# Rework of the kernel's tail: last expert's down projection, its scatter into the residual, and the final output stores for columns 1024 to 2047

A Trainium2 kernel in Tile, reviewed for correctness before it was run.

## The reference

~~~python
import math
import jax, jax.numpy as jnp
from jax import lax
import numpy as np
D_MODEL = 2048
BATCH = 1
SEQ = 256
DEPTH = 1
D_SSM = 1024
SSM_GROUP = 16
N_SSM_GROUPS = D_SSM // SSM_GROUP
SSM_STATE = 64
DT_MIN = 1e-3
DT_MAX = 1e-1
N_HEADS = 8
HEAD_DIM = 128
D_ATT = N_HEADS * HEAD_DIM
Q_BLOCK = 128
N_BRANCHES = 2
D_IN_PROJ = D_SSM + 3 * D_ATT + N_BRANCHES * D_MODEL
N_EXPERT_GROUPS = 4
EXPERTS_PER_GROUP = 8
N_EXPERTS = N_EXPERT_GROUPS * EXPERTS_PER_GROUP
TOP_K_IN_GROUP = 2
D_FF_EXPERT = 512
EPS = 1e-6
kernel_name = "hybrid_s5_stickbreaking_hmoe_block"
def rms_norm(x, g):
    x32 = x.astype(jnp.float32)
    y = x32 * lax.rsqrt(jnp.mean(x32 * x32, axis=-1, keepdims=True) + EPS)
    return (y * g.astype(jnp.float32)).astype(x.dtype)
def _cmul(ar, ai, br, bi):
    return ar * br - ai * bi, ar * bi + ai * br
def s5_mixer(u, lambda_re, lambda_im, log_dt, b_re, b_im, c_re, c_im, d_skip, w_glu):
    bsz, seq_len, _ = u.shape
    u32 = u.astype(jnp.float32).reshape(bsz, seq_len, N_SSM_GROUPS, SSM_GROUP)
    dt = jnp.exp(log_dt.astype(jnp.float32))[:, None]
    lr = lambda_re.astype(jnp.float32)
    li = lambda_im.astype(jnp.float32)
    mag = jnp.exp(lr * dt)
    abar_re, abar_im = mag * jnp.cos(li * dt), mag * jnp.sin(li * dt)
    nr, ni = abar_re - 1.0, abar_im
    den = lr * lr + li * li
    coef_re = (nr * lr + ni * li) / den
    coef_im = (ni * lr - nr * li) / den
    bbar_re, bbar_im = _cmul(coef_re[..., None], coef_im[..., None],
                             b_re.astype(jnp.float32), b_im.astype(jnp.float32))
    bu_re = jnp.einsum('blgh,gph->blgp', u32, bbar_re)
    bu_im = jnp.einsum('blgh,gph->blgp', u32, bbar_im)
    a_re = jnp.broadcast_to(abar_re, (1, seq_len, N_SSM_GROUPS, SSM_STATE))
    a_im = jnp.broadcast_to(abar_im, (1, seq_len, N_SSM_GROUPS, SSM_STATE))
    def combine(left, right):
        a1r, a1i, b1r, b1i = left
        a2r, a2i, b2r, b2i = right
        ar, ai = _cmul(a2r, a2i, a1r, a1i)
        br, bi = _cmul(a2r, a2i, b1r, b1i)
        return ar, ai, br + b2r, bi + b2i
    _, _, xs_re, xs_im = lax.associative_scan(combine, (a_re, a_im, bu_re, bu_im), axis=1)
    y = (jnp.einsum('blgp,ghp->blgh', xs_re, c_re.astype(jnp.float32))
         - jnp.einsum('blgp,ghp->blgh', xs_im, c_im.astype(jnp.float32))
         + d_skip.astype(jnp.float32).reshape(N_SSM_GROUPS, SSM_GROUP) * u32)
    y = y.reshape(bsz, seq_len, D_SSM)
    z = jax.nn.gelu(y)
    out = z * jax.nn.sigmoid(z @ w_glu.astype(jnp.float32))
    return out.astype(u.dtype)
def stick_breaking_attention(q, k, v):
    seq_len = q.shape[1]
    scale = HEAD_DIM ** -0.5
    outs = []
    for blk in range(seq_len // Q_BLOCK):
        q0 = blk * Q_BLOCK
        kl = q0 + Q_BLOCK
        qb, kb, vb = q[:, q0:kl], k[:, :kl], v[:, :kl]
        z = jnp.einsum('bqhd,bkhd->bhqk', qb, kb).astype(jnp.float32) * scale
        q_pos = q0 + jnp.arange(Q_BLOCK)[:, None]
        k_pos = jnp.arange(kl)[None, :]
        causal = k_pos < q_pos
        log_1m_beta = jnp.where(causal, jax.nn.log_sigmoid(-z), 0.0)
        log_tail = lax.cumsum(log_1m_beta, axis=3, reverse=True) - log_1m_beta
        weights = jnp.where(causal, jnp.exp(jax.nn.log_sigmoid(z) + log_tail), 0.0)
        outs.append(jnp.einsum('bhqk,bkhd->bqhd', weights.astype(vb.dtype), vb))
    return jnp.concatenate(outs, axis=1)
def hierarchical_moe(h, rg_w, rg_b, re_w, re_b, w_gate, w_up, w_down):
    bsz, seq_len, d = h.shape
    t = h.reshape(-1, d)
    n_tok = t.shape[0]
    g_prob = jax.nn.softmax((t @ rg_w + rg_b).astype(jnp.float32), axis=-1)
    g_top, g_idx = lax.top_k(g_prob, 1)
    e_logits = (t @ re_w + re_b).astype(jnp.float32).reshape(n_tok, N_EXPERT_GROUPS, EXPERTS_PER_GROUP)
    e_logits = e_logits[jnp.arange(n_tok), g_idx[:, 0]]
    e_prob = jax.nn.softmax(e_logits, axis=-1)
    e_top, e_idx = lax.top_k(e_prob, TOP_K_IN_GROUP)
    e_top = e_top / jnp.sum(e_top, axis=-1, keepdims=True)
    expert_id = g_idx * EXPERTS_PER_GROUP + e_idx
    gate = g_top * e_top
    combine = jnp.sum(jax.nn.one_hot(expert_id, N_EXPERTS, dtype=jnp.float32) * gate[..., None], axis=1)
    combine = combine.astype(t.dtype)
    out = jnp.zeros_like(t)
    for e in range(N_EXPERTS):
        hid = jax.nn.silu(t @ w_gate[e]) * (t @ w_up[e])
        out = out + combine[:, e:e + 1] * (hid @ w_down[e])
    return out.reshape(bsz, seq_len, d)
def setup_inputs(seed: int = 0) -> dict:
    key = jax.random.key(seed)
    ks = jax.random.split(key, 26)
    f32 = jnp.float32
    nrm = lambda k, shape, s: jax.random.normal(k, shape, f32) * s
    G, P, H = N_SSM_GROUPS, SSM_STATE, SSM_GROUP
    x = jax.random.normal(ks[0], (BATCH, SEQ, D_MODEL), f32)
    attn_norm_g = 1.0 + nrm(ks[1], (DEPTH, D_MODEL), 0.02)
    w_in = nrm(ks[2], (DEPTH, D_MODEL, D_IN_PROJ), D_MODEL ** -0.5)
    lambda_re = -0.5 + nrm(ks[3], (DEPTH, G, P), 0.01)
    lambda_im = jnp.pi * jnp.arange(P, dtype=f32)[None, None, :] + nrm(ks[4], (DEPTH, G, P), 0.01)
    log_dt = jax.random.uniform(ks[5], (DEPTH, G), f32, math.log(DT_MIN), math.log(DT_MAX))
    ssm_b_re = nrm(ks[6], (DEPTH, G, P, H), (2.0 * H) ** -0.5)
    ssm_b_im = nrm(ks[7], (DEPTH, G, P, H), (2.0 * H) ** -0.5)
    ssm_c_re = nrm(ks[8], (DEPTH, G, H, P), 0.5 ** 0.5)
    ssm_c_im = nrm(ks[9], (DEPTH, G, H, P), 0.5 ** 0.5)
    ssm_d = nrm(ks[10], (DEPTH, D_SSM), 1.0)
    w_glu = nrm(ks[11], (DEPTH, D_SSM, D_SSM), D_SSM ** -0.5)
    q_norm_g = 1.0 + nrm(ks[12], (DEPTH, HEAD_DIM), 0.02)
    k_norm_g = 1.0 + nrm(ks[13], (DEPTH, HEAD_DIM), 0.02)
    w_branch_ssm = nrm(ks[14], (DEPTH, D_SSM, D_MODEL), D_SSM ** -0.5)
    w_branch_att = nrm(ks[15], (DEPTH, D_ATT, D_MODEL), D_ATT ** -0.5)
    w_out = nrm(ks[16], (DEPTH, D_MODEL, D_MODEL), D_MODEL ** -0.5)
    ffn_norm_g = 1.0 + nrm(ks[17], (DEPTH, D_MODEL), 0.02)
    router_group_w = nrm(ks[18], (DEPTH, D_MODEL, N_EXPERT_GROUPS), D_MODEL ** -0.5)
    router_group_b = nrm(ks[19], (DEPTH, N_EXPERT_GROUPS), 0.01)
    router_expert_w = nrm(ks[20], (DEPTH, D_MODEL, N_EXPERTS), D_MODEL ** -0.5)
    router_expert_b = nrm(ks[21], (DEPTH, N_EXPERTS), 0.01)
    expert_w_gate = nrm(ks[22], (DEPTH, N_EXPERTS, D_MODEL, D_FF_EXPERT), D_MODEL ** -0.5)
    expert_w_up = nrm(ks[23], (DEPTH, N_EXPERTS, D_MODEL, D_FF_EXPERT), D_MODEL ** -0.5)
    expert_w_down = nrm(ks[24], (DEPTH, N_EXPERTS, D_FF_EXPERT, D_MODEL), D_FF_EXPERT ** -0.5)
    return {"x": x, "attn_norm_g": attn_norm_g, "w_in": w_in,
            "lambda_re": lambda_re, "lambda_im": lambda_im, "log_dt": log_dt,
            "ssm_b_re": ssm_b_re, "ssm_b_im": ssm_b_im, "ssm_c_re": ssm_c_re, "ssm_c_im": ssm_c_im,
            "ssm_d": ssm_d, "w_glu": w_glu, "q_norm_g": q_norm_g, "k_norm_g": k_norm_g,
            "w_branch_ssm": w_branch_ssm, "w_branch_att": w_branch_att, "w_out": w_out,
            "ffn_norm_g": ffn_norm_g, "router_group_w": router_group_w, "router_group_b": router_group_b,
            "router_expert_w": router_expert_w, "router_expert_b": router_expert_b,
            "expert_w_gate": expert_w_gate, "expert_w_up": expert_w_up, "expert_w_down": expert_w_down}
def reference(x, attn_norm_g, w_in, lambda_re, lambda_im, log_dt, ssm_b_re, ssm_b_im,
              ssm_c_re, ssm_c_im, ssm_d, w_glu, q_norm_g, k_norm_g, w_branch_ssm,
              w_branch_att, w_out, ffn_norm_g, router_group_w, router_group_b,
              router_expert_w, router_expert_b, expert_w_gate, expert_w_up, expert_w_down):
    bsz, seq_len, _ = x.shape
    splits = [D_SSM, D_SSM + D_ATT, D_SSM + 2 * D_ATT, D_SSM + 3 * D_ATT,
              D_SSM + 3 * D_ATT + D_MODEL]
    for l in range(DEPTH):
        h = rms_norm(x, attn_norm_g[l])
        proj = h @ w_in[l]
        u_ssm, q, k, v, gate_ssm, gate_att = jnp.split(proj, splits, axis=-1)
        y_ssm = s5_mixer(u_ssm, lambda_re[l], lambda_im[l], log_dt[l], ssm_b_re[l], ssm_b_im[l],
                         ssm_c_re[l], ssm_c_im[l], ssm_d[l], w_glu[l])
        q = rms_norm(q.reshape(bsz, seq_len, N_HEADS, HEAD_DIM), q_norm_g[l])
        k = rms_norm(k.reshape(bsz, seq_len, N_HEADS, HEAD_DIM), k_norm_g[l])
        v = v.reshape(bsz, seq_len, N_HEADS, HEAD_DIM)
        y_att = stick_breaking_attention(q, k, v).reshape(bsz, seq_len, D_ATT)
        merged = (jax.nn.sigmoid(gate_ssm) * (y_ssm @ w_branch_ssm[l])
                  + jax.nn.sigmoid(gate_att) * (y_att @ w_branch_att[l]))
        x = x + merged @ w_out[l]
        h2 = rms_norm(x, ffn_norm_g[l])
        x = x + hierarchical_moe(h2, router_group_w[l], router_group_b[l], router_expert_w[l],
                                 router_expert_b[l], expert_w_gate[l], expert_w_up[l], expert_w_down[l])
    return x
_drawn_inputs = setup_inputs
def setup_inputs(seed=0):
    import zlib
    import numpy as np
    out = dict(_drawn_inputs(seed))
    spreads = {}
    factors = {'attn_norm_g': 3.106,
     'lambda_re': 64.0,
     'q_norm_g': 8.0,
     'k_norm_g': 3.713,
     'router_group_b': 19.966,
     'router_expert_b': 26.851,
     'ffn_norm_g': 6.036}
    for name, (base, spread) in spreads.items():
        noise = np.random.default_rng([zlib.crc32(name.encode()), seed]).standard_normal(out[name].shape)
        drawn = base * np.exp(spread * noise) if base else spread * noise
        out[name] = __import__('jax').numpy.asarray(drawn.astype(out[name].dtype))
    for name, factor in factors.items():
        out[name] = (out[name] * factor).astype(out[name].dtype)
    return out
~~~

## The kernel before

This version passed the check below.

Parts that the change does not touch are left out, as marked.

~~~python
import math
from contextlib import ExitStack
import concourse.bass as bass
import concourse.tile as tile
from concourse import mybir
from concourse._compat import with_exitstack
from concourse.masks import make_identity
F32 = mybir.dt.float32
F32R = mybir.dt.float32r
I32 = mybir.dt.int32
AF = mybir.ActivationFunctionType
OP = mybir.AluOpType
AX = mybir.AxisListType
PSUM = bass.MemoryType.PSUM
P = 128
T = 256
D = 2048
EPS = 1e-6
NE = 32
CAP = 32
BIG = 1.0e4
U_LATE = (2, 1)
SHORT = 0.1
D_MERGE = 1
D_X2 = 2
D_ROUTE = 3
# ... lines 27 to 29 left out
U_TR = 3
W0 = 22
SIN_AT = 13
HOLD = 8
X2_AT = 24
TAILB = (24, 24, 0, 0)
LSPLIT = 512
NEG = -1.0e30
MAGIC = 12582912.0
WARM = (36, 8)
# ... lines 40 to 70 left out
def hybrid_block(ctx, tc, A, out):
# ... lines 72 to 77 left out
    U = {i: ctx.enter_context(tc.tile_pool(name=f"u{i}", bufs=1)) for i in range(11) if i != 6}
    def unit(i, shape, dt, name):
        return U[i].tile(shape, dt, name=name, tag="u")
    def slot(h, shape, dt, name):
        return hp.tile(shape, dt, name=name, tag=f"h{h}")
    cp = ctx.enter_context(tc.tile_pool(name="cp", bufs=1))
    wctx = ExitStack()
    cq = wctx.enter_context(tc.tile_pool(name="cq", bufs=1))
    wp = wctx.enter_context(tc.tile_pool(name="wp", bufs=3))
    hp = wctx.enter_context(tc.tile_pool(name="hp", bufs=1))
    pacc = ctx.enter_context(tc.tile_pool(name="pacc", bufs=4, space=PSUM))
    pbg = ctx.enter_context(tc.tile_pool(name="pbg", bufs=2, space=PSUM))
    ctx.enter_context(tc.manual_schedule())
    def acc_tile(name="acc"):
        return pacc.tile([P, 512], F32, name=name, tag="acc")
    def bg_tile(k):
        return pbg.tile([P, 512], F32, name="bg" + "ab"[k], tag="bg" + "ab"[k])
# ... lines 95 to 99 left out
    def dma(i):
# ... lines 101 to 103 left out
        raw_t[i] = wp.tile([P, 2, 512], F32, name="raw", tag="raw")
        sp.dma_start(raw_t[i], src[:, 2 * s:2 * s + 2, :])
    def split(i):
# ... lines 107 to 109 left out
        h = wp.tile([P, 2, 512], F32R, name="wh", tag="wh")
        l = wp.tile([P, 2, 512], F32R, name="wl", tag="wl")
# ... lines 112 to 117 left out
    g1 = cq.tile([P, 16], F32, name="g1")
    small = cq.tile([P, 3, 32], F32, name="lamdt")
    cq.tile([P, 88], F32, name="level")
    dsk = cq.tile([P, 16], F32, name="dsk")
    qkg = cq.tile([P, 2], F32, name="qkg")
    g2 = cp.tile([P, 16], F32, name="g2")
    wrg = cq.tile([P, 16, 36], F32, name="wrg")
    rbias = cp.tile([P, 36], F32, name="rbias")
    ones = cp.tile([P, P], F32, name="ones")
    vec.memset(ones, 1.0)
    tiny = cq.tile([P, 1], F32, name="tiny")
    act.activation(tiny, ones[:, 0:1], AF.Copy)
    ident = cp.tile([P, P], F32, name="ident")
    make_identity(nc, ident)
    uge = cq.tile([P, P], F32, name="uge")
    pool.affine_select(out=uge, in_=ones, pattern=[[-1, P]], compare_op=OP.is_ge, fill=0.0,
                       base=0, channel_multiplier=1)
    ult = cp.tile([P, P], F32, name="ult")
    pool.affine_select(out=ult, in_=ones, pattern=[[1, P]], compare_op=OP.is_gt, fill=0.0,
                       base=0, channel_multiplier=-1)
    nmask = cq.tile([P, P], F32, name="nmask")
# ... lines 139 to 141 left out
    dmask = cq.tile([P, 32], F32, name="dmask")
# ... lines 143 to 146 left out
    iota = cp.tile([P, 32], F32, name="iota")
    pool.iota(iota, pattern=[[1, 32]], base=0, channel_multiplier=0, allow_small_or_imprecise_dtypes=True)
    eidx = cp.tile([P, 1], F32, name="eidx")
    pool.iota(eidx, pattern=[[1, 1]], base=0, channel_multiplier=1, allow_small_or_imprecise_dtypes=True)
    iotan = cp.tile([P, 32], F32, name="iotan")
    vec.tensor_scalar(iotan, iota, -BIG, None, op0=OP.add)
    desc = cp.tile([P, 8], F32, name="desc")
# ... lines 154 to 161 left out
    rstd = cq.tile([P, 2], F32, name="rstd")
    rstdp = cq.tile([P, 2], F32, name="rstdp")
# ... lines 164 to 167 left out
    prog = {"step": 0}
    def b_orient(src, nk, lh, ll, fin, flag=None, par=False):
        st = {}
        def begin():
# ... lines 172 to 222 left out
    S = {}
# ... lines 224 to 238 left out
    def gate_fin(which, n):
        def f(a):
            if n == 0:
                need("qkT" if which == 1 else "att")
                S["gate", which] = unit(3 if which == 1 else 4, [P, 2, D], F32, f"gate{which}")
            for t in range(2):
                act.activation(S["gate", which][:, t, 512 * n:512 * n + 512], a[t], AF.Sigmoid,
# ... lines 246 to 249 left out
    YA = {}
    def att_fin(n):
        def f(a):
            c = slice(512 * n, 512 * n + 512)
            for t in range(2):
                g = S["gate", 1][:, t, c]
# ... lines 256 to 261 left out
    def glu_fin(n):
        def f(a):
# ... lines 264 to 270 left out
            for m in range(0, 4, 2):
                b = slice(4 * n + m, 4 * n + m + 2)
                act.copy(S["ys"][0][:, b], uT[:, b])
                vec.tensor_tensor(S["ys"][1][:, b], uT[:, b], S["ys"][0][:, b], op=OP.subtract)
        return f
    for n in range(2):
        a_orient(A["wglu"][n], 8, lambda k: S["z"][0][:, k], lambda k: S["z"][1][:, k], glu_fin(n), acc4, "z")
    def ssm_fin(n):
        def f(a):
            c = slice(512 * n, 512 * n + 512)
            if n == 0:
                S["m"] = [unit(j, [P, 2, 8, T], F32R, f"m{j}") for j in (1, 0)]
# ... lines 283 to 290 left out
    def merge_tr(n, t):
        ps = bg_tile(t)
        for i in range(4):
            k = 4 * n + i
            pe.transpose(ps[:, P * i:P * i + P], S["gate", 1][:, t, P * k:P * k + P], ident)
        tt = slice(P * t, P * t + P)
        pv = ps.rearrange("p (i c) -> p i c", i=4)
        ks = slice(4 * (n % 2), 4 * (n % 2) + 4)
        m = S["m"][n // 2]
        act.copy(m[:, 0, ks, tt], pv)
        vec.tensor_tensor(m[:, 1, ks, tt], pv, m[:, 0, ks, tt], op=OP.subtract)
    for n in range(4):
        b_orient(A["wbs"][n], 8, lambda k: S["ys"][0][:, k], lambda k: S["ys"][1][:, k], ssm_fin(n))
    ssq = cp.tile([P, 2, 4], F32, name="ssq")
    def out_fin(n):
        def f(a):
            c = slice(512 * n, 512 * n + 512)
            x2 = S["x2"]
            if n == 0:
                S["xt2"] = {}
                S["lg"] = [bg_tile(1), bg_tile(1)]
            for t in range(2):
                vec.tensor_tensor(x2[:, t, c], x2[:, t, c], a[t], op=OP.add)
            for t in range(2):
                later(D_X2 if n < 3 else 1, lambda t=t: x2_tr(n, t))
            for t in range(2):
                later(D_ROUTE if n < 3 else 2, lambda t=t: route_mm(n, t))
        return f
    def x2_tr(n, t):
        ps = bg_tile(0)
        for i in range(4):
            k = 4 * n + i
            pe.transpose(ps[:, P * i:P * i + P], S["x2"][:, t, P * k:P * k + P], ident)
        xt = S["xt2"][n, t] = slot((2 * n + t) % 4, [P, 4, P], F32, "xt2")
        act.copy(xt, ps.rearrange("p (i c) -> p i c", i=4))
        junk = slot(4 + (2 * n + t) % 4, [P, 512], F32, "junk")
        xs = S["x2"][:, t, 512 * n:512 * n + 512]
        if n < 3:
            act.activation(junk, xs, AF.Square, accum_out=ssq[:, t, n:n + 1])
            if n == 2 and t == 1:
                act.activation(tiny, ones[:, 0:1], AF.Sqrt)
        else:
            vec.scalar_tensor_tensor(junk, xs, 1.0, xs, op0=OP.mult, op1=OP.mult, accum_out=ssq[:, t, n:n + 1])
    def route_mm(n, t):
# ... lines 335 to 350 left out
    def x_load(k0, k1):
        sp.dma_start(xT[:, k0:k1], A["xT"][:, k0:k1])
    raw0 = wp.tile([P, 2, 512], F32, name="raw", tag="raw")
    src0 = subs[0][0]
    nc.scalar.dma_start(g1, A["g1"])
    for k in range(2):
        x_load(k, k + 1)
        sp.dma_start(raw0[:, k], src0[:, k])
    dma(1)
    x_load(2, 4)
    dma(2)
    x_load(4, 8)
    wps = acc_tile()
    for _ in range(W0):
        pe.transpose(wps[:, 0:P], ident, ident)
    hl_t[0] = tuple(wp.tile([P, 2, 512], F32R, name=n, tag=n) for n in ("wh", "wl"))
    for k in range(2):
# ... lines 368 to 375 left out
    BC = unit(8, [P, 8, 32, 16], F32, "BC")
    def side_load(k):
        if k == 0:
            sp.dma_start(dsk, A["ssm_d"])
            sp.dma_start(qkg, A["qkg"])
            sp.dma_start(g2, A["g2"])
            sp.dma_start(rbias, A["rb"])
        elif k < 5:
            sp.dma_start(BC[:, k - 1], A["bc"][:, k - 1])
        else:
            sp.dma_start(wrg, A["wr"])
            prog["side"] = True
    rtmp = cq.tile([P, 3, 2, 2], F32, name="rtmp")
    xsq01 = slot(0, [P, 2, T], F32, "xsq01")
    xsq = [xsq01[:, 0], xsq01[:, 1], slot(1, [P, T], F32, "xsq2")]
    def init_stats():
        yield 0
        for at, j, red in ((4, 0, None), (6, 1, (0, 0, 8)), (9, 2, (1, 8, 12)), (12, 3, (2, 12, 16))):
            while prog["step"] < at:
                if prog["step"] == 2 and "sl" not in prog:
                    prog["sl"] = True
                    side_load(0)
                yield 0
# ... lines 399 to 405 left out
        side_load(5)
        ps = bg_tile(0)
        for o in range(2):
            for t in range(2):
                tt = slice(t, T, 2) if o else slice(P * t, P * t + P)
                for j in range(3):
                    pe.matmul(ps[:, 2 * o + t:2 * o + t + 1], xsq[j][:, tt], ones[:, 0:1], start=(j == 0), stop=(j == 2))
# ... lines 413 to 415 left out
        vec.tensor_copy(rstdp, rtmp[:, 0, 1])
        prog["rstd"] = True
        yield -1
        vec.tensor_tensor(wrg, wrg, g2[:, :, None].to_broadcast([P, 16, 36]), op=OP.mult)
        vec.tensor_scalar(qkg[:, 0:1], qkg[:, 0:1], float(P) ** -0.5, None, op0=OP.mult)
        yield 0.8
    coef = [cq.tile([P, 2, 2, 16], F32, name=f"coef{h}") for h in range(2)]
    prod = [cq.tile([P, 2, 2, 16], F32, name=f"prod{h}") for h in range(2)]
    def scan(Vs):
        at = [1, 1]
        while ("V", 0) not in prog:
            yield 0
        yield -1
        while min(at) < P:
            on = [h for h in range(2) if ("V", h) in prog and at[h] < P]
            for h in on:
                X, c = Vs[h], at[h]
# ... lines 433 to 439 left out
            if len(on) == 1:
                load["vec"] += 0.4
            yield 1 if on else 0
        prog["scan"] = True
    def ssm():
        SE = pool
# ... lines 446 to 448 left out
        smi = cq.tile([P, 32], I32, name="smi")
# ... lines 450 to 460 left out
        def mul(a, b, o=None):
            return tt(new() if o is None else o, a, b, OP.mult)
        def dexp(x, out):
            xc, n, r, p = new(), new(), new(), new()
# ... lines 465 to 489 left out
        BBD = unit(9, [P, 2, 32, 2, 32], F32, "BBD")
        CBD = unit(5, [P, 4, 32, 32], F32, "CBD")
        pool.memset(BBD.rearrange("p a b t c -> p (a b t c)"), 0.0)
        pool.memset(CBD.rearrange("p a b c -> p (a b c)"), 0.0)
        yield 0
        while prog["step"] < SIN_AT:
# ... lines 496 to 512 left out
        for h in range(2):
            hs = slice(16 * h, 16 * h + 16)
            SE.tensor_copy(coef[h][:, 0, 0], a2r[:, hs])
            SE.tensor_copy(coef[h][:, 0, 1], a2i[:, hs])
# ... lines 517 to 527 left out
        def part(a, g):
            return a[64 * g:64 * g + 64]
        while "side" not in prog:
            yield 0
        Br, Bi, Cr, Ci = (BC[:, i] for i in range(4))
# ... lines 533 to 546 left out
        for g in range(2):
            act.copy(diag(BBD, 0, g), part(bre, g))
            tt(diag(CBD, 2, g), part(t1, g), part(tw[2], g), OP.subtract, vec)
        yield 0
        tt(t2, Cr, bc(ai), OP.mult, vec)
        for g in range(2):
            act.copy(diag(BBD, 1, g), part(bim, g))
            vec.scalar_tensor_tensor(diag(CBD, 3, g), part(t2, g), -1.0, part(tw[3], g), op0=OP.mult, op1=OP.subtract)
        yield 0
        tt(t1, bre, bc(ar), OP.mult, vec)
        for g in range(2):
            tt(diag(BBD, 2, g), part(t1, g), part(tw[0], g), OP.subtract, vec)
            act.copy(diag(CBD, 0, g), part(Cr, g))
        yield 0
        tt(t2, bim, bc(ar), OP.mult, vec)
# ... lines 562 to 565 left out
        BT = unit(4, [P, 16, 2, P], F32, "BT")
        for b in range(0, 16, 2):
            ps = bg_tile(b // 2 % 2)
            for i in range(2):
                for s in range(2):
                    pe.transpose(ps[:, T * i + P * s:T * i + P * s + P],
                                 BBD[:, s, 2 * (b + i):2 * (b + i) + 2].rearrange("p a t c -> p (a t c)"), ident)
            act.copy(BT[:, b:b + 2], ps.rearrange("p (i s c) -> p i s c", i=2, s=2))
            yield 0.7
        CB = cq.tile([P, 16, 32], F32, name="CB")
        vec.tensor_tensor(CB, dmask[:, None, :].to_broadcast([P, 16, 32]), dsk[:, :, None].to_broadcast([P, 16, 32]),
                          op=OP.mult)
        ps = bg_tile(1)
        for b in range(16):
            for i in range(2):
# ... lines 581 to 585 left out
        for i in range(2):
            r = slice(64 * i, 64 * i + 32)
            vec.tensor_tensor(CB[r], CB[r], ps[r].rearrange("p (b c) -> p b c", b=16), op=OP.add)
        while "u" not in prog:
            yield 0
        yield 0
# ... lines 592 to 594 left out
        for b in range(8):
            tiles = [bg_tile(0), bg_tile(1)]
            for ri in range(2):
                for i in range(2):
                    r = slice(64 * i, 64 * i + 64)
                    for a in range(2):
                        pe.matmul(tiles[i][:, T * a + P * ri:T * a + P * ri + P], BT[r, 2 * b + a, ri], uS[r, 2 * b + a],
                                  start=True, stop=True, tile_position=(64 * i, 0))
            for i in range(2):
                src = tiles[i].rearrange("p (a r c) -> p r a c", a=2, r=2)
                j = 4 * (b % 4) + i
                act.copy(Vs[b // 4][:, :, j:j + 3:2], src)
            if b % 4 == 3:
                prog["V", b // 4] = True
            yield 0
        while "scan" not in prog:
            yield 0
        yield 0
        for b in range(8):
            pp = [bg_tile(0), bg_tile(0)]
            X = Vs[b // 4]
            for par in (1, 0):
                ps = pp[par]
                for si in range(3):
                    for j in range(4):
                        js = slice(32 * j, 32 * j + 32)
                        i = 4 * (b % 4) + j
                        r = 64 * (j % 2) + 32 * par
                        if si == 0:
                            pe.matmul(ps[js, 0:P], CB[r:r + 32, 2 * b + j // 2],
                                      uS[r:r + 32, 2 * b + j // 2], start=True, stop=False, tile_position=(r, 32 * j))
                        elif par == 1:
                            pe.matmul(ps[js, 0:P], CBD[:, si - 1, 4 * b + j], X[:, si - 1, i],
                                      start=False, stop=(si == 2), tile_position=(0, 32 * j))
                        else:
                            pe.matmul(ps[js, 1:P], CBD[:, 1 + si, 4 * b + j], X[:, si - 1, i, 0:P - 1],
                                      start=False, stop=(si == 2), tile_position=(0, 32 * j))
                act.copy(yT[:, b, par::2], ps[:, 0:P])
            prog["y", b] = True
            yield 0
    def gelu():
        while "scan" not in prog:
            yield 0
        while "att" not in prog:
            yield 0
        zz = unit(9, [P, 2, 8, T], F32R, "zz")
        S["z"] = (zz[:, 0], zz[:, 1])
        c0 = math.sqrt(2.0 / math.pi) * 0.044715
        stage = [0] * 4
        while min(stage) < 5:
            for p in range(4):
                y, w = yT[:, 2 * p:2 * p + 2], uT[:, 2 * p:2 * p + 2]
                k = stage[p]
                if k > 4 or ("y", 2 * p + 1) not in prog:
                    continue
                if k == 0:
# ... lines 651 to 653 left out
                elif k == 2:
                    act.activation(w, w, AF.Tanh, scale=c0)
                    vec.tensor_scalar(y, y, 0.5, None, op0=OP.mult)
                elif k == 3:
                    vec.scalar_tensor_tensor(y, w, 1.0, y, op0=OP.add, op1=OP.mult)
                    act.copy(S["z"][0][:, 2 * p:2 * p + 2], y)
                else:
                    vec.tensor_tensor(S["z"][1][:, 2 * p:2 * p + 2], y, S["z"][0][:, 2 * p:2 * p + 2], op=OP.subtract)
                stage[p] += 1
            yield 0
        prog["z"] = True
    hst = cq.tile([P, 3, 2, 2, 8], F32, name="hst")
    def attention():
        while ("qkv", 1, 1) not in prog:
            yield 0
        yield 0
# ... lines 670 to 686 left out
        QT = [slot(h, [P, 2, T], F32, f"qkT{h}") for h in range(8)]
        for h in range(8):
            ps = bg_tile(h % 2)
            for a in range(2):
                for t in range(2):
                    pe.transpose(ps[:, T * a + P * t:T * a + P * t + P], qk[:, a, t, P * h:P * h + P], ident)
            for a in range(2):
                act.activation(QT[h][:, a], ps[:, T * a:T * a + T], AF.Copy, scale=qkg[:, a:a + 1])
            yield 0.6
        prog["qkT"] = True
        while ("V", 1) not in prog:
            yield 0
        AT = unit(4, [P, 2, 2, 2, 3, P], F32, "AT")
        gens.insert(0, heads(QT, AT[:, 0], (0, 2)))
        gens.insert(1, heads(QT, AT[:, 1], (4, 6)))
    def heads(QT, at, firsts):
# ... lines 703 to 706 left out
        for h0 in firsts:
            for i in range(2):
                h = h0 + i
                ps = bg_tile(1)
                pe.matmul(ps[:, 0:T], QT[h][:, 1, 0:P], QT[h][:, 0], start=True, stop=True)
                pe.matmul(ps[:, T:T + P], QT[h][:, 1, P:T], QT[h][:, 0, P:T], start=True, stop=True)
                act.copy(zf[:, i, P:T], ps[:, P:T])
                vec.tensor_tensor(z[:, i, 0:3:2], ps[:, 0:384].rearrange("p (a b) -> p a b", a=3)[:, 0:3:2],
                                  nmask[:, None, :].to_broadcast([P, 2, P]), op=OP.add)
# ... lines 716 to 722 left out
            for i in range(2):
                ps = bg_tile(0)
                pe.matmul(ps[:, 0:T], uge, ef[:, i, 0:T], start=True, stop=False)
                pe.matmul(ps[:, P:T], ones, ef[:, i, T:384], start=False, stop=True)
                pe.matmul(ps[:, T:384], uge, ef[:, i, T:384], start=True, stop=True)
                vec.tensor_tensor(zf[:, i], zf[:, i], ps[:, 0:384], op=OP.subtract)
                yield 0
            act.activation(ef, zf, AF.Exp)
            yield EX1
            while ("qkv", 2, 1) not in prog:
                yield 0
            v = S["v"]
            ps = bg_tile(1)
            for i in range(2):
                vs = slice(P * (h0 + i), P * (h0 + i) + P)
                pe.matmul(ps[:, T * i:T * i + T], v[:, 0, vs], ef[:, i, 0:T], start=True, stop=False)
                pe.matmul(ps[:, T * i + P:T * i + T], v[:, 1, vs], ef[:, i, T:384], start=False, stop=True)
            for i in range(2):
                y = slot(h0 + i, [P, 2, T], F32R, f"ya{h0 + i}")
                act.copy(y[:, 0], ps[:, T * i:T * i + T])
                vec.tensor_tensor(y[:, 1], ps[:, T * i:T * i + T], y[:, 0], op=OP.subtract)
                YA[h0 + i] = (y[:, 0], y[:, 1])
            yield 0
        if len(YA) == 8:
            prog["att"] = True
    ring = [U[i] for i in (10, 8, 9, 2, 7, 4, 3, 1)]
    used = [0]
# ... lines 750 to 756 left out
    def load_piece():
        n = nextp[0]
        if n >= len(pieces):
            return
        j = n % 11 if n < 22 else (n - 22) % 10
        j += n >= 22 and j > 5
        if used[0] <= held.get(j, -1):
            return
        held[j] = n
        e, i = pieces[n]
        tl = ring[j].tile([P, 4, 1024], F32, name="ew", tag="u")
        src = A["wgu"][e][:, 4 * i:4 * i + 4] if i < 4 else A["wd"][e][:, 4 * i - 16:4 * i - 12]
        if n < 7:
            for k in range(4):
                ahead.append(lambda k=k: sp.dma_start(tl[:, k], src[:, k]))
        else:
            for c0, cw in (((0, 1024),) if n < len(pieces) - 1 else ((0, LSPLIT), (LSPLIT, 1024 - LSPLIT))):
                sp.dma_start(tl[:, :, c0:c0 + cw], src[:, :, c0:c0 + cw])
        ptile[e, i] = tl
        nextp[0] += 1
# ... lines 777 to 781 left out
    def run_pend():
        k = 0
        while k < len(pend):
            if pend[k][0] <= prog["step"]:
                pend.pop(k)[1]()
            else:
                k += 1
    def need(flag):
        while flag not in prog:
            assert gens
            for g in list(gens):
                if next(g, None) is None:
                    gens.remove(g)
    SLACK = 1.0
    CREDIT = 1.0
    BURST = 1.0
# ... lines 798 to 801 left out
    for i in range(nsub):
# ... lines 803 to 805 left out
        dma(i + 5)
        if i < 12 and i % 2:
            x_prep(i + 3)
        if i % 2 == 0 and i < 8:
            x_load(i + 8, i + 10)
        if s == 0:
# ... lines 812 to 817 left out
        pe0 = load["pe"]
        for g in (gens[:1] if i < HOLD else list(gens)):
            while rest.get(g, 0) <= i:
                if load["pe"] > pe0 + BURST or load["vec"] > load["pe"] + SLACK or load["act"] > load["pe"] + SLACK:
# ... lines 822 to 830 left out
        if i == first_out - X2_AT:
            S["x2"] = unit(5, [P, 2, D], F32, "x2")
            for t in range(2):
                for c in range(2):
                    cs = slice(1024 * c, 1024 * c + 1024)
                    ahead.append(lambda t=t, cs=cs: sp.dma_start(S["x2"][:, t, cs], A["x"][t][:, cs]))
        if i >= first_out - X2_AT - 8 and (i % 2 == 0 or 0 <= i - first_out + X2_AT < 4):
            if not ahead and nextp[0] < 7:
                load_piece()
            if ahead:
# ... lines 841 to 848 left out
    rt = ctx.enter_context(tc.tile_pool(name="rt", bufs=1, reuse_waits="tile"))
    for i in range(3):
        ring.append(ctx.enter_context(tc.tile_pool(name=f"w{i}", bufs=1, reuse_waits="tile")))
    def keep_busy(n):
        ps = acc_tile()
        for _ in range(n):
            pe.transpose(ps[:, 0:P], ident, ident)
    keep_busy(WARM[0])
    r2 = cp.tile([P, 4, 2], F32, name="r2")
    vec.tensor_reduce(r2[:, 0], ssq, axis=AX.X, op=OP.add)
# ... lines 859 to 861 left out
    lg = rt.tile([P, 2, 36], F32, name="lgs")
    for t in range(2):
        vec.scalar_tensor_tensor(lg[:, t], S["lg"][t][:, 0:36], rs2[:, t:t + 1], rbias, op0=OP.mult, op1=OP.add)
    R1 = rt.tile([P, 2, 2], F32, name="R1")
    R4 = rt.tile([P, 9, 2, 4], F32, name="R4")
    R32 = rt.tile([P, 6, 2, 4, 8], F32, name="R32")
    OV = rt.tile([32, 35], F32, name="OV")
    oli = rt.tile([1, 33], I32, name="oli")
    def first_max(oh, x, m, one, wide):
        n, bc = x.shape[-1], lambda a: a.to_broadcast(list(x.shape))
        ds = desc[:, None, None, 8 - n:8] if wide else desc[:, None, 8 - n:8]
        ex = lambda a: bc(a[:, :, :, None] if wide else a[:, :, None])
        vec.tensor_reduce(m, x, axis=AX.X, op=OP.max)
        yield
# ... lines 876 to 887 left out
    m1, m2 = R4[:, 2], R4[:, 3]
    for _ in zip(first_max(oh1, el, m1, R4[:, 4], True), first_max(oh_g, gl, R1[:, 0], R1[:, 1], False)):
        pass
    ohb = oh_g[:, :, :, None].to_broadcast([P, 2, 4, 8])
# ... lines 892 to 894 left out
    vec.scalar_tensor_tensor(el2, oh1, NEG, el, op0=OP.mult, op1=OP.add)
    for i, _ in enumerate(first_max(oh2, el2, m2, R4[:, 4], True)):
        if i < len(side):
            side[i]()
# ... lines 899 to 903 left out
    M = R32[:, 3].rearrange("p t g e -> p t (g e)")
    rk = bg_tile(1)
    pe.matmul(rk[:, 0:64], ult, R32[:, 3].rearrange("p t g e -> p (t g e)"), start=True, stop=False)
    pe.matmul(rk[:, 32:64], ones, M[:, 0], start=False, stop=True)
    keep_busy(WARM[1])
    gsum = R1[:, 1]
    vec.tensor_reduce(gsum, gx, axis=AX.X, op=OP.add)
# ... lines 911 to 913 left out
    G = R32[:, 2].rearrange("p t g e -> p t (g e)")
# ... lines 915 to 924 left out
    def overflow():
        ps = bg_tile(1)
        for t in range(2):
            pe.matmul(ps[0:32, 0:1], M[:, t], ones[:, 0:1], start=(t == 0), stop=(t == 1))
        vec.tensor_scalar(OV[:, 0:1], ps[0:32, 0:1], float(CAP), None, op0=OP.is_gt)
        vec.tensor_tensor(OV[:, 33:34], OV[:, 0:1], eidx[0:32], op=OP.mult)
        pe.matmul(ps[0:32, 1:2], ult[0:32, 0:32], OV[:, 0:1], start=True, stop=True)
        vec.tensor_copy(OV[:, 34:35], ps[0:32, 1:2])
        vec.tensor_scalar(OV[:, 1:33], iota[0:32], OV[:, 34:35], OV[:, 33:34], op0=OP.is_equal, op1=OP.mult)
        pe.matmul(ps[0:1, 2:35], ones[0:32, 0:1], OV[:, 0:33], start=True, stop=True)
        vec.tensor_copy(oli, ps[0:1, 2:35])
    XY = unit(0, [P, 2, 16, P], F32, "XY")
    XB = XY[:, 0]
    Y4 = XY[:, 1].rearrange("p a b -> p (a b)")
    SC = [None, None]
    def gather(q):
        EQ = rt.tile([P, 2, 4, 32], F32, name="EQ")
        SL = rt.tile([P, 2, P], F32, name="SL")
        es = slice(4 * q, 4 * q + 4)
        EQf = EQ.rearrange("p t e c -> p t (e c)")
        def select(e0, e1):
            n = e1 - e0
            vec.tensor_tensor(EQ[:, :, e0:e1], slotv[:, :, 4 * q + e0:4 * q + e1][:, :, :, None].to_broadcast([P, 2, n, 32]),
                              iotan[:, None, None, :].to_broadcast([P, 2, n, 32]), op=OP.is_equal)
            cs = slice(32 * e0, 32 * e1)
            for t in range(2):
                vec.tensor_scalar(SL[:, t, cs], EQf[:, t, cs], rs2[:, t:t + 1], None, op0=OP.mult)
        def fetch(k0, n):
            ps = bg_tile(0)
            for i in range(n):
                for t in range(2):
                    pe.matmul(ps[:, P * i:P * i + P], x2[:, t, P * (k0 + i):P * (k0 + i) + P], SL[:, t],
                              start=(t == 0), stop=(t == 1))
            vec.tensor_tensor(XB[:, k0:k0 + n], ps[:, 0:P * n].rearrange("p (i c) -> p i c", i=n),
                              g2[:, k0:k0 + n, None].to_broadcast([P, n, P]), op=OP.mult)
        select(0, 4)
        for k0 in range(0, 16, 4):
            for d in range(0, 4, 2 if q == 0 and k0 == 0 else 4):
                fetch(k0 + d, 2 if q == 0 and k0 == 0 else 4)
            yield
        if q == 0:
            gates()
        vec.tensor_tensor(EQ, EQ, G[:, :, es][:, :, :, None].to_broadcast([P, 2, 4, 32]), op=OP.mult)
        ps = bg_tile(1)
        for t in range(2):
            pe.transpose(ps[:, P * t:P * t + P], EQf[:, t], ident)
        sc = rt.tile([P, T], F32, name="sc", tag=f"sc{q % 2}")
        act.copy(sc, ps[:, 0:T])
        SC[q % 2] = sc
        if q == 0:
            overflow()
    def gate_up(e, gen):
        q, i = divmod(e, 4)
        gu = acc_tile()
        for k4 in range(4):
            next(gen, None)
            if k4 == (1 if e == 0 else 0):
                next(gen, None)
            if e >= NE - 2:
                keep_busy(24)
            w = ptile[e, k4]
            for kk in range(4):
                k = 4 * k4 + kk
                for j in range(4):
                    pe.matmul(gu[32 * j:32 * j + 32, 0:T], XB[:, k, 32 * i:32 * i + 32], w[:, kk, T * j:T * j + T],
                              start=(k == 0), stop=(k == 15), tile_position=(0, 32 * j))
            used[0] += 1
            load_piece()
        for _ in gen:
            pass
        sg = rt.tile([P, P], F32, name="sg", tag=f"sg{e % 2}")
        act.activation(sg, gu[:, 0:P], AF.Silu)
        vec.tensor_tensor(sg, sg, gu[:, P:T], op=OP.mult)
        ht = bg_tile(1)
        pe.transpose(ht[:, 0:P], sg, ident)
        hT = rt.tile([P, P], F32, name="hT", tag=f"hT{e % 2}")
        act.copy(hT, ht[:, 0:P])
        return hT
    def down(e, hT, dn, c0, cw):
        i = e % 4
        w = ptile[e, 4 + c0 // 1024]
        n4 = cw // 4
        for j in range(4):
            for c in range(4):
                x0 = c0 % 1024 + n4 * c
                pe.matmul(dn[32 * c:32 * c + 32, c0 // 4:c0 // 4 + n4], hT[:, 32 * j:32 * j + 32],
                          w[:, j, x0:x0 + n4], start=(j == 0), stop=(j == 3), tile_position=(0, 32 * c))
        if (c0 + cw) % 1024 == 0:
            used[0] += 1
            load_piece()
        for c in range(4):
            act.copy(Y4[32 * i:32 * i + 32, c0 + n4 * c:c0 + n4 * c + n4], dn[32 * c:32 * c + 32, c0 // 4:c0 // 4 + n4])
    def scatter(q, n, ts=(0, 1)):
        if q == 0 and n == 0:
            S["acc"] = unit(3, [P, 2, D], F32, "accv")
        accv = S["acc"]
        c = slice(512 * n, 512 * n + 512)
        for t in ts:
            ps = acc_tile()
            pe.matmul(ps, SC[q % 2][:, P * t:P * t + P], Y4[:, c], start=True, stop=True)
            vec.tensor_tensor(accv[:, t, c], (x2 if q == 0 else accv)[:, t, c], ps, op=OP.add)
            if q == NE // 4 - 1:
                sp.dma_start(out[t][:, c], accv[:, t, c])
    while nextp[0] < 11:
        load_piece()
    for e in range(NE - 2):
        hT = gate_up(e, gather(e // 4) if e % 4 == 0 else iter(()))
        dn = acc_tile()
        for c0 in (0, 1024):
            down(e, hT, dn, c0, 1024)
            if e % 4 == 3:
                for n in range(c0 // 512, c0 // 512 + 2):
                    scatter(e // 4, n)
    pair = [(e, gate_up(e, iter(())), acc_tile()) for e in (NE - 2, NE - 1)]
    q = NE // 4 - 1
    keep_busy(TAILB[0])
    down(*pair[0], 0, 1024)
    keep_busy(TAILB[1])
    down(*pair[1], 0, 1024)
    scatter(q, 0)
    scatter(q, 1)
    keep_busy(TAILB[2])
    down(*pair[0], 1024, 1024)
    keep_busy(TAILB[3])
    down(*pair[1], 1024, LSPLIT)
    scatter(q, 2, (0,))
    down(*pair[1], 1024 + LSPLIT, 1024 - LSPLIT)
    scatter(q, 2, (1,))
    scatter(q, 3)
    accv = S["acc"]
    XO = unit(2, [P, 16, T], F32, "XO")
    WO = [unit(u, [P, 4, 1024], F32, f"WO{u}") for u in (4, 9, 7, 0)]
    hO = unit(8, [P, 2, 512], F32, "hO")
    hOT = unit(1, [P, 4, T], F32, "hOT")
    novr = nc.values_load(oli[0:1, 0:1], min_val=0, max_val=15)
    with tc.For_i(0, novr) as it:
        er = nc.values_load(oli[0:1, bass.ds(it + 1, 1)], min_val=0, max_val=NE - 1)
        gp = [acc_tile() for _ in range(4)]
        for k4 in range(4):
            sp.dma_start(WO[k4], A["wgu"][bass.ds(er, 1), :, 4 * k4:4 * k4 + 4, :].rearrange("a p k c -> p (a k) c"))
            for t in range(2):
                ps = bg_tile(0)
                for i in range(4):
                    k = 4 * k4 + i
                    pe.transpose(ps[:, P * i:P * i + P], x2[:, t, P * k:P * k + P], ident)
                vec.tensor_tensor(XO[:, 4 * k4:4 * k4 + 4, P * t:P * t + P], ps.rearrange("p (i c) -> p i c", i=4),
                                  g2[:, 4 * k4:4 * k4 + 4, None].to_broadcast([P, 4, P]), op=OP.mult)
            for i in range(4):
                k = 4 * k4 + i
                for t in range(2):
                    for hf in range(2):
                        pe.matmul(gp[2 * t + hf], XO[:, k, P * t:P * t + P], WO[k4][:, i, 512 * hf:512 * hf + 512],
                                  start=(k == 0), stop=(k == 15))
        for t in range(2):
            for hf in range(2):
                g4 = gp[2 * t + hf].rearrange("p (j s c) -> p j s c", j=2, s=2)
                h4 = hO[:, t, T * hf:T * hf + T].rearrange("p (j c) -> p j c", j=2)
                act.activation(h4, g4[:, :, 0], AF.Silu, scale=rs2[:, t:t + 1])
                vec.scalar_tensor_tensor(h4, g4[:, :, 1], rs2[:, t:t + 1], h4, op0=OP.mult, op1=OP.mult)
            ps = bg_tile(1)
            for j in range(4):
                pe.transpose(ps[:, P * j:P * j + P], hO[:, t, P * j:P * j + P], ident)
            vec.tensor_copy(hOT[:, :, P * t:P * t + P], ps.rearrange("p (j c) -> p j c", j=4))
        for j2 in range(2):
            sp.dma_start(WO[j2], A["wd"][bass.ds(er, 1), :, 4 * j2:4 * j2 + 4, :].rearrange("a p k c -> p (a k) c"))
        for t in range(2):
            for n in range(4):
                ps = acc_tile()
                for j in range(4):
                    pe.matmul(ps, hOT[:, j, P * t:P * t + P], WO[n // 2][:, j, 512 * (n % 2):512 * (n % 2) + 512],
                              start=(j == 0), stop=(j == 3))
                c = slice(512 * n, 512 * n + 512)
                vec.scalar_tensor_tensor(accv[:, t, c], ps, Go[:, t, bass.ds(er, 1)], accv[:, t, c],
                                         op0=OP.mult, op1=OP.add)
            sp.dma_start(out[t], accv[:, t])
def _layout(inputs):
    import numpy as np
    g = {k: np.asarray(v) for k, v in inputs.items()}
    c = np.ascontiguousarray
    def tiles(w):
        k, n = w.shape
        return c(w.reshape(k // P, P, n // 512, 512).transpose(2, 1, 0, 3))
    def pair(a):
        return a.reshape(32, 2, 64, -1).transpose(1, 2, 0, 3).reshape(P, 32, -1)
    x = g["x"].reshape(T, D)
    out = {
# ... lines 1111 to 1113 left out
        "win": tiles(g["w_in"][0]),
        "lamdt": c(np.stack([pair(g["lambda_re"][0])[..., 0], pair(g["lambda_im"][0])[..., 0],
                             pair(np.repeat(g["log_dt"][0][:, None], 64, 1))[..., 0]], 1)),
        "bc": c(np.stack([pair(g["ssm_b_re"][0]), pair(g["ssm_b_im"][0]),
                          pair(g["ssm_c_re"][0].transpose(0, 2, 1)), pair(g["ssm_c_im"][0].transpose(0, 2, 1))], 1)),
        "ssm_d": c(np.repeat(g["ssm_d"].reshape(16, 2, 1, 32), 2, 2).reshape(16, P).T),
        "qkg": c(np.stack([g["q_norm_g"][0], g["k_norm_g"][0]], 1)),
# ... lines 1121 to 1132 left out
def kernel(**inputs):
# ... lines 1134 to 1136 left out
    arrays = _layout(inputs)
    nc = _bacc.Bacc("TRN2", target_bir_lowering=False, num_devices=1, dynamic_dma_scratch_size=1024)
    aps = {n: nc.dram_tensor(n, a.shape, mybir.dt.from_np(a.dtype), kind="ExternalInput").ap() for n, a in arrays.items()}
    out = nc.dram_tensor("out", (2, P, D), F32, kind="ExternalOutput").ap()
# ... lines 1141 to 1145 left out
~~~

## The change

The change shortens the chain after the last weight piece arrives. For the last two 512-column blocks, the contribution of the first three experts of the quad (`Y4[0:96]`) is put into PSUM ahead of time. The last expert's result then goes from its packed `dn` layout into one `yl` copy and is scattered with `SCr`, a block-placed, zero-padded copy of its scatter rows, so the four copies into `Y4` disappear. For the very last block the residual is added on the tensor engine through `ident`, so ScalarE can evacuate and store it beside VectorE and the SP queue.

~~~diff
--- before.py
+++ after.py
@@ -999,9 +999,9 @@
         pe.transpose(ht[:, 0:P], sg, ident)
         hT = rt.tile([P, P], F32, name="hT", tag=f"hT{e % 2}")
         act.copy(hT, ht[:, 0:P])
         return hT
-    def down(e, hT, dn, c0, cw):
+    def down(e, hT, dn, c0, cw, copy=True):
         i = e % 4
         w = ptile[e, 4 + c0 // 1024]
         n4 = cw // 4
         for j in range(4):
@@ -1011,9 +1011,9 @@
                           w[:, j, x0:x0 + n4], start=(j == 0), stop=(j == 3), tile_position=(0, 32 * c))
         if (c0 + cw) % 1024 == 0:
             used[0] += 1
             load_piece()
-        for c in range(4):
+        for c in range(4) if copy else ():
             act.copy(Y4[32 * i:32 * i + 32, c0 + n4 * c:c0 + n4 * c + n4], dn[32 * c:32 * c + 32, c0 // 4:c0 // 4 + n4])
     def scatter(q, n, ts=(0, 1)):
         if q == 0 and n == 0:
             S["acc"] = unit(3, [P, 2, D], F32, "accv")
@@ -1036,22 +1036,47 @@
                 for n in range(c0 // 512, c0 // 512 + 2):
                     scatter(e // 4, n)
     pair = [(e, gate_up(e, iter(())), acc_tile()) for e in (NE - 2, NE - 1)]
     q = NE // 4 - 1
+    SCr = rt.tile([P, 4, T], F32, name="SCr")
+    pool.memset(SCr, 0.0)
+    for c in range(4):
+        act.copy(SCr[32 * c:32 * c + 32, c], SC[q % 2][96:128])
     keep_busy(TAILB[0])
     down(*pair[0], 0, 1024)
     keep_busy(TAILB[1])
     down(*pair[1], 0, 1024)
     scatter(q, 0)
     scatter(q, 1)
     keep_busy(TAILB[2])
     down(*pair[0], 1024, 1024)
-    keep_busy(TAILB[3])
-    down(*pair[1], 1024, LSPLIT)
-    scatter(q, 2, (0,))
-    down(*pair[1], 1024 + LSPLIT, 1024 - LSPLIT)
-    scatter(q, 2, (1,))
-    scatter(q, 3)
+    accv = S["acc"]
+    ends = {}
+    for n in (2, 3):
+        c = slice(512 * n, 512 * n + 512)
+        for t in range(2):
+            ps = ends[n, t] = acc_tile() if n == 2 else bg_tile(t)
+            if n == 3 and t == 1:
+                pe.matmul(ps, ident, accv[:, t, c], start=True, stop=False)
+            pe.matmul(ps, SC[q % 2][0:96, P * t:P * t + P], Y4[0:96, c], start=not (n == 3 and t == 1), stop=False)
+    for n in (2, 3):
+        c = slice(512 * n, 512 * n + 512)
+        e, hT, dn = pair[1]
+        if n == 3:
+            dn = acc_tile()
+        down(e, hT, dn, 512 * n, 512, copy=False)
+        yl = rt.tile([P, P], F32, name="yl", tag=f"sg{n % 2}")
+        act.copy(yl, dn[:, P * n:P * n + P])
+        for t in range(2):
+            ps = ends[n, t]
+            for g in range(4):
+                pe.matmul(ps[:, P * g:P * g + P], SCr[:, g, P * t:P * t + P], yl, start=False, stop=(g == 3))
+            if n == 3 and t == 1:
+                act.copy(accv[:, t, c], ps)
+                nc.scalar.dma_start(out[t][:, c], accv[:, t, c])
+            else:
+                vec.tensor_tensor(accv[:, t, c], accv[:, t, c], ps, op=OP.add)
+                sp.dma_start(out[t][:, c], accv[:, t, c])
     accv = S["acc"]
     XO = unit(2, [P, 16, T], F32, "XO")
     WO = [unit(u, [P, 4, 1024], F32, f"WO{u}") for u in (4, 9, 7, 0)]
     hO = unit(8, [P, 2, 512], F32, "hO")
~~~

## The check

The check is the build for the chip, then a run in the instruction-level simulator with its race detector on. The run must end, and the outputs must be finite and agree with the reference within bounds. The ways it can end:

A. it passes
B. a data race: two accesses to the same memory (SBUF, PSUM or DRAM) that nothing orders, a PSUM bank conflict among them
C. a semaphore race: a wait that different increments can meet, or an increment or clear that is not ordered with a wait and can change what the wait sees
D. deadlock or hang: instructions wait on each other for ever, whether the build finds the cycle, the simulator stops, or the run times out
E. NaN or inf turns up in an output or on the way
F. wrong values: finite, but they differ from the reference by more than the check allows
G. a read of memory that was never written or still holds another tile's data, or an access out of bounds
H. the build refuses the kernel: no space, an operand or instruction that the hardware rules do not allow, or a check of the builder such as low-precision accumulation
I. the chip stops the program with an error

## The review, before the run

**Layout of the new scatter.** `down(e, hT, dn, 512 * n, 512, copy=False)` has `n4 = 128`. It writes `dn[32c:32c+32, 128n:128n+128]` from weight columns `c0 % 1024 + 128*c`.
- `yl[32c+s, x]` is therefore Y of expert 31, slot s, column 512n+128c+x.
- `SCr[32c:32c+32, c]` holds `SC[q % 2][96:128]`, and every other row is zero.
- The K=128 matmul for group g keeps only rows 32g..32g+31 and lands in `ps[:, P * g:P * g + P]`. That is the right column range.
- Rows 96:128 belong to 31 % 4 = 3, so the expert is right. `Y4[96:128, 1024:]` still holds expert 27, but only `Y4[0:96, c]` is read.

**PSUM accumulation.** Each `ends` tile is a whole bank.
- Its first matmul has `start=True` over 128 partitions × 512 columns, so all written-bits are set. Later `start=False` writes add.
- For (3,1) the `ident` matmul starts and the `SC` matmul continues.
- Matmuls in between go to other banks, so no `start` clears these bits (the Trainium skill, "PSUM — Partial Sum Buffer").
- Only the last column group carries `stop`. The attention code and `rk` already read regions that no matmul with `stop` wrote.

**PSUM slots.** Tag `acc` has 4.
- At `ends[2,0]`, dn of expert 30 has had its last copy, the scatter tiles are released, and only dn of expert 31 is live.
- The two `ends[2,*]` make three. The new `dn` for n=3 takes a fourth, and by then the n=2 tiles are finished in program order anyway.
- `ends[3,t]` takes one of two slots in each of `bga` and `bgb`.
- `keep_busy(0)` never writes its tile, as before.

No allocation needs a release that comes later in the code, so there is no deadlock.

**dn reuse.** For n=2, columns 256:384 of the old `dn` are written after ACT read 0:256, and the bank dependency orders them. For n=3 only 384:512 of the new tile is written, and only that is read.

**SBUF reuse.** `yl` uses `sg0` and `sg1`, whose last readers are the transposes in `gate_up`, with the same shape and dtype. `hT1`, `sc1` and `ptile[31, 5]` stay live. `used[0]` is incremented once, at n=3, as before.

**SCr initialisation.** Pool clears all of it, ACT overwrites four blocks, then PE reads. Each step depends on the one before. Quadrant-shifted ACT copies already occur in `down`.

**accv and out.** PE reads `accv[:, 1, 1536:2048]` after quad 6 was added. `act.copy` overwrites it after the accumulation ends. All eight output blocks are stored once. The ACT-queue store covers disjoint DRAM columns. If the overflow loop runs, its VectorE write to `accv` must wait for that store's read, and the later SP store follows VectorE.

**Space, the place of least trust.** `SCr` adds 4·256·4 = 4096 bytes per partition.
- The old peak holds `cq` + `wp` (36 KiB) + `hp` (16 KiB). The later phase holds `rt` + 48 KiB of rings in the same area, so about 4 KiB was spare.
- The visible `rt` tiles come to about 8.4 KiB. Visible `cq` tiles come to about 7.9 KiB, with some lines hidden.
- Units 160 KiB + `cp` 2.1 + `rt` 12.4 + rings 48 is about 222.5 KiB. That is under 224 KiB minus the 1 KiB given by `dynamic_dma_scratch_size=1024`, assuming that argument is the whole carveout.

It fits, narrowly. The rings shift by 4 KiB, but everything they now overlay is used earlier in program order.

**K = 96.** `SC[...][0:96]` starts at partition 0 and should run as a full-height tile. It is new here but ordinary.

**Numerics.** All operands are F32. The identity product keeps `accv` at the accuracy of the other fp32 matmuls, and the sum order changes only slightly.

A 0.88, B 0.02, C 0.01, D 0.015, E 0.005, F 0.015, G 0.01, H 0.04, I 0.005

Forecast: A.

## The result

The version passed the check. It also gave the right result on a Trainium2 chip.

## An earlier try

An earlier version of this change failed with a data race:

~~~text
PsumBankConflict: PSUM bank conflict (core 0): PE WRITE(acc_10886) and the earlier PE WRITE(acc_10886) both use PSUM bank 0, partitions 0-31, and nothing orders them: the earlier instruction is PE instruction #6814 and engine PE is only synchronized with PE instructions through #6813. PSUM collision: two Tensor Engine matmuls from different row tiles (stationary operands at SBUF partitions 0 and 32, tiling mode 32x128) write the same PSUM bank quadrant (partitions 0-127 and 0-127) without ordering. The PE array runs different row tiles of one tiling mode concurrently; on trn2 this is NRT error 1004 (PSUM_COLLISION) at 4 or more fp32 columns per matmul and silently wrong sums at 1-2 columns. Order the two with a semaphore wait, or put them on different banks. (neuron-cc's scheduler fences such pairs, in a pass concourse does not run; Tile serializes the accesses to each PSUM bank.)
Prior Instruction I-10913 :  PE Matmult wait:S[Activation_49]>=739 out=[dt.float32@acc_10886_set:[[512, 128], [1, 128]]] in=[dt.float32@yl_10911_set:[[128, 32], [1, 128]], dt.float32@SCr_10754_set:[[256, 32], [1, 128]]] start_tensor_calc=False stop_tensor_calc=True tile_size=(32, 128) tile_position=(0, 0) 
[cut]
~~~

From that version to this one:

~~~diff
--- before.py
+++ after.py
@@ -1031,21 +1031,22 @@
         hT = gate_up(e, gather(e // 4) if e % 4 == 0 else iter(()))
         dn = acc_tile()
         for c0 in (0, 1024):
             down(e, hT, dn, c0, 1024)
             if e % 4 == 3:
                 for n in range(c0 // 512, c0 // 512 + 2):
                     scatter(e // 4, n)
     pair = [(e, gate_up(e, iter(())), acc_tile()) for e in (NE - 2, NE - 1)]
     q = NE // 4 - 1
-    SCr = rt.tile([P, T], F32, name="SCr")
+    SCr = rt.tile([P, 4, T], F32, name="SCr")
+    pool.memset(SCr, 0.0)
     for c in range(4):
-        act.copy(SCr[32 * c:32 * c + 32], SC[q % 2][96:128])
+        act.copy(SCr[32 * c:32 * c + 32, c], SC[q % 2][96:128])
     keep_busy(TAILB[0])
     down(*pair[0], 0, 1024)
     keep_busy(TAILB[1])
     down(*pair[1], 0, 1024)
     scatter(q, 0)
     scatter(q, 1)
     keep_busy(TAILB[2])
     down(*pair[0], 1024, 1024)
     accv = S["acc"]
@@ -1062,21 +1063,19 @@
         e, hT, dn = pair[1]
         if n == 3:
             dn = acc_tile()
         down(e, hT, dn, 512 * n, 512, copy=False)
         yl = rt.tile([P, P], F32, name="yl", tag=f"sg{n % 2}")
         act.copy(yl, dn[:, P * n:P * n + P])
         for t in range(2):
             ps = ends[n, t]
             for g in range(4):
-                r = slice(32 * g, 32 * g + 32)
-                pe.matmul(ps[:, P * g:P * g + P], SCr[r, P * t:P * t + P], yl[r], start=False, stop=True,
-                          tile_position=(32 * g, 0))
+                pe.matmul(ps[:, P * g:P * g + P], SCr[:, g, P * t:P * t + P], yl, start=False, stop=(g == 3))
             if n == 3 and t == 1:
                 act.copy(accv[:, t, c], ps)
                 nc.scalar.dma_start(out[t][:, c], accv[:, t, c])
             else:
                 vec.tensor_tensor(accv[:, t, c], accv[:, t, c], ps, op=OP.add)
                 sp.dma_start(out[t][:, c], accv[:, t, c])
     accv = S["acc"]
     XO = unit(2, [P, 16, T], F32, "XO")
     WO = [unit(u, [P, 4, 1024], F32, f"WO{u}") for u in (4, 9, 7, 0)]
~~~

## Which parts matter

Each of these was run through the same check:

- the change without its part at lines 1048 to 1053 (from `keep_busy(TAILB[3])`) of the kernel before: passed the check

## Why

**Row tiles in one PSUM bank.** An earlier run decides this place. In that version each group multiplied 32 rows, `SCr[r, ...]` by `yl[r]`, with `tile_position=(32 * g, 0)`. The four groups wrote disjoint columns `ps[:, P * g:P * g + P]` of one bank, all on 128 partitions.

The check stopped it with a `PsumBankConflict` between "stationary operands at SBUF partitions 0 and 32". The printed instruction has `tile_size=(32, 128)`. The output is an `acc` tile, which places it in the pass with `n == 2`, because `ends[3, t]` comes from `bg_tile(t)`. Which `t` it belongs to is not counted out here. The Trainium skill, page "PSUM — Partial Sum Buffer", gives the rule: unordered TensorE writes from different row tiles of one tiling mode into one bank and quadrant collide. The disjoint columns of the four groups did not help.

The final version removes the row tiles. `pe.matmul(ps[:, P * g:P * g + P], SCr[:, g, P * t:P * t + P], yl, start=False, stop=(g == 3))` contracts over all 128 partitions for every `g`. No two of the four now run on different row tiles. The selection of rows 32g to 32g+31 has moved into the data: `act.copy(SCr[32 * c:32 * c + 32, c], SC[q % 2][96:128])` fills one block per group, and the rest is zero.

**The zeros.** `pool.memset(SCr, 0.0)` comes before those copies in code order, and they overwrite the same tile, so Tile orders memset, copies and matmuls. Without the memset, three quarters of each group's rows would never have been written, and the matmuls would read NaN or bytes of an earlier tile, which the check does not let pass (not run). With the old `[P, T]` shape and full-height matmuls, each group would sum all four column blocks and give finite wrong values (not run).

**Accumulation.** The first matmul into each `ends` tile has `start` true over the whole bank: the `Y4[0:96, c]` product, or `ident` for `n == 3 and t == 1`. All later ones pass `start=False`. A `start=True` in the group loop would clear the written-bits of the whole bank. Group 0 would overwrite the partial sum in its own columns, and so would each later group (not run).

**PSUM slots.** Tag `acc` has four. While the `ends` tiles are filled, `dn` of the last expert still has accesses to come. With it, `ends[2, 0]` and `ends[2, 1]` make three, and the new `dn` for `n == 3` makes four.

Had `ends[3, t]` also come from `acc_tile()`, `ends[3, 1]` would be a fifth tile. Its first write stands before the remaining accesses of `dn` and of the other `ends` tiles in code order. It would wait for a slot that only those later instructions free, and some of them sit behind it on PE (not run).

**SBUF space.** `SCr` takes 4 KiB per partition. The run that keeps the old tail from `keep_busy(TAILB[3])` on still allocates, clears and fills `SCr`, and it passed. So that setup fits and is harmless. That run does not exercise the new matmuls.

**Not settled.** No tool text shows how the 96-row matmul is tiled; the pass shows only that it is accepted beside the 128-row ones. Whether any expert overflows on the checked inputs is not shown. The order between the ACT-queue store and the loop's later `sp.dma_start(out[t], accv[:, t])` therefore rests on reading the code.

## On a chip

This version also gave the right result on a Trainium2 chip, so the pass is backed by a chip run, as the result states. Nothing shown gives the speed of the new tail, and nothing shows whether the overflow loop ran there.

## The review in hindsight

The forecast was right. The steps that carried it were the trace of `yl` and `SCr` ("The K=128 matmul for group g keeps only rows 32g..32g+31") and the count of `acc` slots, and both hold up.

There is one real gap. Four matmuls into one bank, preceded by one of 96 rows, raise the question of row tiles, and that is where the earlier try failed. The review checked the written-bits and the `stop` flags there, not the row tiles: "Matmuls in between go to other banks, so no `start` clears these bits". On tiling it says only "should run as a full-height tile" of the 96-row operand, without stating the collision rule it guards against. The line `SCr[:, g, P * t:P * t + P], yl` settles the question for the four groups, since both operands span 128 partitions. The review used that line for values and not for this.

Space was named as the place of least trust. The conclusion that it fits was right, and the run with the old tail kept confirms that `SCr` fits. How much room is left is not shown.

## What to carry to other kernels

When small matmuls are packed by row groups, check which PSUM bank and quadrant each writes. Different row tiles of one tiling mode must not write the same bank and quadrant unordered, even at disjoint columns. Placing the small operand in a zeroed full-height block, against a full-height second operand, takes those matmuls off separate row tiles; the version that did so passed here. In return, the zeros must really be written, the rows they meet in the other operand must be written and finite, and no `start` may fall in a bank and quadrant where a partial sum is still to be added to.
